# A change to a kernel

A Trainium2 kernel in raw Bass. Each change is traced through the code before it is run; then its result is given, and at the end why.

## The inputs

From the reference program:

~~~python
D_MODEL = 1024
BATCH = 1
SEQ = 256
DEPTH = 1
MLA_HEADS = 8
MLA_NOPE_DIM = 64
MLA_ROPE_DIM = 32
MLA_QK_DIM = MLA_NOPE_DIM + MLA_ROPE_DIM
MLA_V_DIM = 64
MLA_Q_LORA = 256
MLA_KV_LORA = 128
MLA_WIDTH = MLA_HEADS * MLA_V_DIM
MOBA_HEADS = 8
MOBA_HEAD_DIM = 64
MOBA_BLOCK = 256
MOBA_TOPK = 3
MOBA_WIDTH = MOBA_HEADS * MOBA_HEAD_DIM
MIX_WIDTH = MLA_WIDTH + MOBA_WIDTH
IN_SPLITS = [
    MLA_Q_LORA,
    MLA_Q_LORA + MLA_KV_LORA,
    MLA_Q_LORA + MLA_KV_LORA + MLA_ROPE_DIM,
    MLA_Q_LORA + MLA_KV_LORA + MLA_ROPE_DIM + MOBA_WIDTH,
    MLA_Q_LORA + MLA_KV_LORA + MLA_ROPE_DIM + 2 * MOBA_WIDTH,
]
IN_WIDTH = MLA_Q_LORA + MLA_KV_LORA + MLA_ROPE_DIM + 3 * MOBA_WIDTH
ROPE_THETA = 10000.0
NORM_EPS = 1e-6
ATTN_Q_BLOCK = 128
MOBA_Q_CHUNK = 16
N_GROUPS = 4
EXPERTS_PER_GROUP = 8
N_EXPERTS = N_GROUPS * EXPERTS_PER_GROUP
EXPERT_TOPK = 2
EXPERT_HIDDEN = 256
MOE_ROW_BLOCK = 256
kernel_name = 'hymba_style_mla_moba_hiermoe_block'
def setup_inputs(seed: int = 0) -> dict:
    key = jax.random.key(seed)
    ks = jax.random.split(key, 32)
    f32 = jnp.float32
    L = DEPTH
    def dense(k, shape, fan_in):
        return jax.random.normal(k, shape, f32) * fan_in ** -0.5
    def gain(k, n):
        return 1.0 + 0.02 * jax.random.normal(k, (L, n), f32)
    return {
        'x': jax.random.normal(ks[0], (BATCH, SEQ, D_MODEL), f32),
        'attn_norm_g': gain(ks[1], D_MODEL),
        'w_in': dense(ks[2], (L, D_MODEL, IN_WIDTH), D_MODEL),
        'mla_q_lat_g': gain(ks[3], MLA_Q_LORA),
        'w_q_up': dense(ks[4], (L, MLA_Q_LORA, MLA_HEADS * MLA_QK_DIM), MLA_Q_LORA),
        'mla_kv_lat_g': gain(ks[5], MLA_KV_LORA),
        'w_kv_up': dense(ks[6], (L, MLA_KV_LORA, MLA_HEADS * (MLA_NOPE_DIM + MLA_V_DIM)), MLA_KV_LORA),
        'mla_q_head_g': gain(ks[7], MLA_QK_DIM),
        'mla_k_head_g': gain(ks[8], MLA_QK_DIM),
        'moba_q_head_g': gain(ks[9], MOBA_HEAD_DIM),
        'moba_k_head_g': gain(ks[10], MOBA_HEAD_DIM),
        'out_norm_mla_g': gain(ks[11], MLA_WIDTH),
        'out_norm_moba_g': gain(ks[12], MOBA_WIDTH),
        'w_out': dense(ks[13], (L, MIX_WIDTH, D_MODEL), MIX_WIDTH),
        'ffn_norm_g': gain(ks[14], D_MODEL),
        'w_router_group': dense(ks[15], (L, D_MODEL, N_GROUPS), D_MODEL),
        'b_router_group': 0.01 * jax.random.normal(ks[16], (L, N_GROUPS), f32),
        'w_router_expert': dense(ks[17], (L, D_MODEL, N_EXPERTS), D_MODEL),
        'b_router_expert': 0.01 * jax.random.normal(ks[18], (L, N_EXPERTS), f32),
        'w_gate': dense(ks[19], (L, N_EXPERTS, D_MODEL, EXPERT_HIDDEN), D_MODEL),
        'w_up': dense(ks[20], (L, N_EXPERTS, D_MODEL, EXPERT_HIDDEN), D_MODEL),
        'w_down': dense(ks[21], (L, N_EXPERTS, EXPERT_HIDDEN, D_MODEL), EXPERT_HIDDEN),
    }
def setup_inputs(seed=0):
    import zlib
    import numpy as np
    out = dict(_drawn_inputs(seed))
    spreads = {}
    factors = {'mla_q_lat_g': 4.153,
     'mla_q_head_g': 4.225,
     'mla_k_head_g': 3.032,
     'moba_q_head_g': 4.926,
     'moba_k_head_g': 3.533,
     'out_norm_mla_g': 3.508,
     'out_norm_moba_g': 3.921,
     'ffn_norm_g': 2.683,
     'b_router_group': 8.0,
     'b_router_expert': 5.717}
    for name, (base, spread) in spreads.items():
        noise = np.random.default_rng([zlib.crc32(name.encode()), seed]).standard_normal(out[name].shape)
        drawn = base * np.exp(spread * noise) if base else spread * noise
        out[name] = jnp.asarray(drawn.astype(out[name].dtype))
    for name, factor in factors.items():
        out[name] = (out[name] * factor).astype(out[name].dtype)
    return out
~~~

## The kernel

This version passes the check below. Parts that the changes do not touch are left out, as marked.

~~~python
from contextlib import ExitStack
import numpy as np
import concourse.bass as bass
from concourse import mybir
P = 128
S = 256
NT = S // P
D = 1024
KT = D // P
H = 8
NOPE, RD, QK = 64, 32, 96
DH = 64
QL, KVL = 256, 128
IN_W = QL + KVL + RD + 3 * H * DH
C0 = QL + KVL + RD
NG, EPG = 4, 8
NE = NG * EPG
HID = 256
C = 32
EB = P // C
NB = NE // EB
OVC = S // C - 1
OVB = 2 * S // C // EB
OFF = 1000.0
EPS = 1e-6
NEG = -1.0e30
SLOT = 3 * KT * HID
KEY = S
# ... lines 29 to 31 left out
ALU = mybir.AluOpType
ACT = mybir.ActivationFunctionType
AX = mybir.AxisListType
CI, CM, CR, CS = 0, 128, 256, 384
CONST_W = CS + C
ROPE_W = 2 * DH + 2 * RD
def shape_constants():
# ... lines 39 to 43 left out
    c[:, CS:CS + C] = np.tile(np.eye(C), (P // C, 1))
# ... lines 45 to 51 left out
def layer(nc, a, out):
    with ExitStack() as ctx:
        def sb(name, shape, dt=F32):
            return ctx.enter_context(nc.sbuf_tensor(name, shape, dt))
        def sem(name):
            return ctx.enter_context(nc.semaphore(name))
        ring = sb("ring", [P, EB * SLOT])
        w_in = ring[:, EB * SLOT - KT * IN_W:EB * SLOT].rearrange("p (k n) -> p k n", k=KT)
# ... lines 60 to 64 left out
        actT = sb("actT", [P, KT, S])
        hn = actT[:, :, :].rearrange("p k n -> p (k n)").rearrange("p (t k n) -> p t k n", t=NT, k=KT)
        const = sb("const", [P, CONST_W])
        ident = const[:, CI:CI + P]
        rope = sb("rope", [P, NT, ROPE_W])
        zone = sb("zone", [P, 2 * H * QK + 2 * H * QK + H * P + NT * C0 + NT * H * DH + NT * H * P + 2 * H * DH])
        z0 = 0
        def in_zone(n):
            nonlocal z0
            z0 += n
            return zone[:, z0 - n:z0]
# ... lines 76 to 84 left out
        mq = sb("mq", [P, NT, H * DH])
# ... lines 86 to 105 left out
        gf = sb("gf", [P, KT])
        go = sb("go", [P, KT])
        gql = sb("gql", [P, 2])
        gkvl = sb("gkvl", [P, 1])
        g_row = sb("g_row", [P, 2 * QK + 2 * DH])
        b_row = sb("b_row", [P, NG + NE])
# ... lines 112 to 117 left out
        eps = sb("eps", [P, 1])
        ones = sb("ones", [P, P])
        st = sb("st", [P, 160])
# ... lines 121 to 124 left out
        rt = mq[:, :, :].rearrange("p t n -> p (t n)")
# ... lines 126 to 133 left out
        W = NE * OVC
# ... lines 135 to 140 left out
        def scratch_of(lo, n):
            return rt[:, lo:lo + NT * n].rearrange("p (t n) -> p t n", t=NT)
# ... lines 143 to 156 left out
        assert z0 <= zone.shape[1]
        zeros = y_sb[:, 0:256].bitcast(BF16)
        ov = mk_flat[:, 616:616 + 3 * P]
        there, place = [rt[:, 384 + n * W:384 + (n + 1) * W] for n in range(2)]
        scratch = ka_flat[:, 3 * W + OVB * P:4 * W + OVB * P]
        B = [ctx.enter_context(nc.psum_tensor(f"bank{i}", [P, 512], F32)) for i in range(8)]
        names = """const_in gains_in wup_in wout_in wr_in setup pool_const tables
            gx_in x_rt rx_ready xT_done actT_ready proj_done raw_ready lat_rt latn_ready latT_done latT_ready
            lift_done raw2_ready mv_ready sq_done red_done rt_done swap_done heads_ready headT_done headT_act headT_dve
            score_done max_ready exp_done pT_done pT_even pT_odd pv_done o_ready o_rt oT_done mixT_ready
            outp_done x1b_ready x1_ready x1_rt hT_done h2T_ready logit_done hn_ready lg_ready r_exp r_max rank_in rank_done
            key_ready keybc_done keybc_ready hot_ready gath_done xg_ready up_done u_ready fold_done sil_ready g_ready
            down_done y_dve y_act back_ready scat_done weight_ready nb_ready ovk_ready ovt_done ov_ready y_out
# ... lines 170 to 183 left out
        def ms_h(u):
            return st_h[:, 16 * u:16 * u + 8]
        def r_h(u):
            return st_h[:, 16 * u + 8:16 * u + 16]
        UNITS = [("mq", 0), ("mk", 0), ("mq", 1), ("mk", 1), ("qa", 0), ("ka", 0), ("qa", 1), ("ka", 1)]
        RAW = {("mq", 0): 3, ("mq", 1): 4, ("mk", 0): 5, ("mk", 1): 6}
        RAW2 = {("qa", 0): 2, ("ka", 0): 4, ("qa", 1): 6, ("ka", 1): 8}
        def wait_raw(eng, unit):
            if unit in RAW:
                eng.wait_ge(s["raw_ready"], RAW[unit])
            else:
                eng.wait_ge(s["raw2_ready"], RAW2[unit])
        class Steps:
            def __init__(self, eng, name):
                self.eng, self.sem, self.n = eng, s[name], 0
            def __call__(self, ins):
                self.n += 1
                ins.then_inc(self.sem, 1)
                self.eng.wait_ge(self.sem, self.n)
        def load_expert(eng, i, e):
            base = i * SLOT
            n = KT * HID
            for j, w in enumerate((a["w_gate"], a["w_up"])):
                eng.dma_start(ring[:, base + j * n:base + (j + 1) * n],
                              w[0, e].rearrange("(p k) n -> p (k n)", k=KT)).then_inc(gu_in[i], 16)
        def load_down(eng, i, e):
            base = i * SLOT + 2 * KT * HID
            eng.dma_start(ring[:, base:base + 2 * D].rearrange("p (j n) -> p j n", j=2),
                          a["w_down"][0, e].rearrange("(j p) n -> p j n", j=2)).then_inc(dn_in[i], 16)
        TURNS = [(u, 0) for u in range(4)] + [(u, n) for u in range(4, 8) for n in range(2)]
        def turn_of(n):
            u, half = TURNS[n]
            kind, t = UNITS[u]
            full = {"mq": mqT, "mk": mkT, "qa": qaT, "ka": kaT}[kind]
            w = P if kind[0] == "m" else QK
            return u, half, full[0:w, 4 * half:4 * half + 4, t * P:(t + 1) * P], (6, 2, 7, 3)[n] if n < 4 else 7
        def head_turned(eng, n):
            _, _, dst, bank = turn_of(n)
            eng.wait_ge(s["headT_done"], n + 1)
            copy = eng.tensor_copy if n % 2 else eng.copy
            copy(dst, B[bank][0:dst.shape[0], :].rearrange("p (h s) -> p h s", h=4)).then_inc(s[("headT_act", "headT_dve")[n % 2]], 1)
        def head_pT(eng, h):
            eng.wait_ge(s["pT_done"], h + 1)
            if h >= 3:
                eng.wait_ge(s["pv_done"], h - 2)
            copy = eng.copy if h % 2 else eng.tensor_copy
            copy(pT_sb[:, h % 3, :], B[2 + h % 2][:, 0:3 * P]).then_inc(s[("pT_even", "pT_odd")[h % 2]], 1)
        block = ctx.enter_context(nc.Block())
        @block.sync
        def _(sp):
            sp.dma_start(x_sb[:, 0, :], a["x"][0, 0:P, :]).then_inc(x_in[0], 16)
            sp.dma_start(const[:, :], a["consts"]).then_inc(s["const_in"], 16)
            sp.dma_start(x_sb[:, 1, :], a["x"][0, P:2 * P, :]).then_inc(x_in[1], 16)
            sp.dma_start(gx[:, :], a["attn_norm_g"][0].rearrange("(p k) -> p k", k=KT)).then_inc(s["gx_in"], 16)
            w = a["w_in"][0].rearrange("(p k) n -> p k n", k=KT)
            for k in range(KT):
                sp.dma_start(w_in[:, k, :], w[:, k, :]).then_inc(win_in[k], 16)
            sp.dma_start(wup[:, 0:2 * H * QK], a["w_q_up"][0].rearrange("(p k) n -> p (k n)", k=2)).then_inc(s["wup_in"], 16)
            sp.dma_start(w_kvup, a["w_kv_up"][0]).then_inc(s["wup_in"], 16)
            for g in range(2):
                sp.dma_start(w_out[:, 4 * g:4 * g + 4, :], a["w_out"][0, 512 * g:512 * g + 512, :].rearrange("(p k) n -> p k n", k=4)).then_inc(s["wout_in"], 16)
            sp.wait_ge(s["proj_done"], 8)
            for i in (2, 3):
                load_expert(sp, i, i - 2)
                load_down(sp, i, i - 2)
            sp.wait_ge(s["headT_done"], 4)
            for dst, src in ((w_r[:, :, 0:NG], a["w_router_group"]), (w_r[:, :, NG:], a["w_router_expert"])):
                sp.dma_start(dst, src[0].rearrange("(p k) n -> p k n", k=KT)).then_inc(s["wr_in"], 16)
            sp.wait_ge(s["pv_done"], 2 * H)
            for x in range(2):
                for j, w in enumerate((a["w_gate"], a["w_up"])):
                    sp.dma_start(spares[x][:, j * KT * HID:(j + 1) * KT * HID], w[0, EB + x].rearrange("(p k) n -> p (k n)", k=KT)).then_inc(gu_spare[x], 16)
                sp.dma_start(spare_down[x], a["w_down"][0, EB + x].rearrange("(j p) n -> p j n", j=2)).then_inc(dn_spare[x], 16)
            sp.wait_ge(s["outp_done"], 8)
            for i in (0, 1):
                load_expert(sp, i, i + 2)
                load_down(sp, i, i + 2)
            def reload(i, last, e):
                sp.wait_ge(s["up_done"], last + 1)
                load_expert(sp, i, e)
                sp.wait_ge(s["down_done"], last + 1)
                load_down(sp, i, e)
            for last, (i, e) in enumerate(((2, EB + 2), (3, EB + 3), (0, 2 * EB), (1, 2 * EB + 1))):
                reload(i, last, e)
            with sp.Fori(2, NB - 1) as b:
                for i in (2, 3):
                    reload(i, EB * b - EB + i, EB * b + i)
                for i in (0, 1):
                    reload(i, EB * b + i, EB * b + EB + i)
            for i in (2, 3):
                reload(i, EB * (NB - 2) + i, EB * (NB - 1) + i)
            sp.wait_ge(s["nb_ready"], 1)
            n_ov = sp.value_load(nb_i[0:1, 0:1], min_val=0, max_val=OVB)
            with sp.If(n_ov > 0):
                sp.wait_ge(s["ov_ready"], 1)
                with sp.Fori(0, n_ov) as v:
                    for i in range(EB):
                        e = sp.value_load(eid_i[0:1, bass.ds(EB * v + i, 1)], min_val=0, max_val=NE - 1)
                        sp.wait_ge(s["up_done"], EB * v + EB * NB - EB + i + 1)
                        for j, w in enumerate((a["w_gate"], a["w_up"])):
                            sp.dma_start(ring[:, i * SLOT + j * KT * HID:i * SLOT + (j + 1) * KT * HID],
                                         w[0].rearrange("e (p k) n -> p e (k n)", k=KT)[:, bass.ds(e, 1), :]).then_inc(gu_in[i], 16)
                        sp.wait_ge(s["down_done"], EB * v + EB * NB - EB + i + 1)
                        sp.dma_start(down_w[i], a["w_down"][0].rearrange("e (j p) n -> p (e j) n", j=2)[:, bass.ds(2 * e, 2), :]).then_inc(dn_in[i], 16)
            for t in range(NT):
                for hf in range(2):
                    sp.wait_ge(s["y_out"], 2 * t + hf + 1)
                    sp.dma_start(out[0, t * P:(t + 1) * P, 512 * hf:512 * hf + 512], staged[:, t, 512 * hf:512 * hf + 512]).then_inc(s["y_stored"], 16)
            sp.wait_ge(s["y_stored"], 16 * 4)
        @block.gpsimd
        def _(pool):
            step = Steps(pool, "pool_step")
            gains = [(gql[:, :], a["mla_q_lat_g"][0].rearrange("(p k) -> p k", k=2)),
                     (gkvl[:, :], a["mla_kv_lat_g"][0].rearrange("(p k) -> p k", k=1)),
                     (g_row[:, 0:QK], a["mla_q_head_g"].to_broadcast([P, QK])),
                     (g_row[:, QK:2 * QK], a["mla_k_head_g"].to_broadcast([P, QK])),
                     (g_row[:, 2 * QK:2 * QK + DH], a["moba_q_head_g"].to_broadcast([P, DH])),
                     (g_row[:, 2 * QK + DH:], a["moba_k_head_g"].to_broadcast([P, DH])),
                     (go[:, 0:4], a["out_norm_mla_g"][0].rearrange("(p k) -> p k", k=4)),
                     (go[:, 4:8], a["out_norm_moba_g"][0].rearrange("(p k) -> p k", k=4)),
                     (gf[:, :], a["ffn_norm_g"][0].rearrange("(p k) -> p k", k=KT)),
                     (b_row[:, 0:NG], a["b_router_group"].to_broadcast([P, NG])),
                     (b_row[:, NG:], a["b_router_expert"].to_broadcast([P, NE])),
                     (rope[:, :, :], a["rope"].rearrange("(t p) n -> p t n", p=P))]
            for dst, src in gains:
                pool.dma_start(dst, src).then_inc(s["gains_in"], 16)
            pool.wait_ge(s["gains_in"], 16 * 12)
            gq, gk = g_row[:, 0:QK], g_row[:, QK:2 * QK]
            for n, g in enumerate((g_row[:, 2 * QK:2 * QK + DH], g_row[:, 2 * QK + DH:])):
                for t in range(NT):
                    pool.tensor_tensor(tc_m[:, n, t, :], rope[:, t, 0:DH], g, ALU.mult)
                    for h0, h1 in ((0, DH // 2), (DH // 2, 0)):
                        pool.tensor_tensor(ts_m[:, n, t, h0:h0 + DH // 2], rope[:, t, DH + h0:DH + h0 + DH // 2],
# ... lines 317 to 326 left out
            for u, (kind, t) in enumerate(UNITS):
# ... lines 328 to 330 left out
                if kind in ("mq", "mk"):
# ... lines 332 to 338 left out
                    pool.wait_ge(s["sq_done"], u + 1)
                    pool.tensor_tensor(x, x, tc_m[:, n, t, :].unsqueeze(1).to_broadcast([P, H, DH]), ALU.mult).then_inc(s["swap_done"], 1)
                elif kind == "qa":
                    x = qa[:, t, :].rearrange("p (h d) -> p h d", h=H)
# ... lines 343 to 347 left out
                    pool.wait_ge(s["sq_done"], u + 1)
                    pool.tensor_tensor(x, x, tc_a[:, 0, t, :].unsqueeze(1).to_broadcast([P, H, QK]), ALU.mult).then_inc(s["swap_done"], 1)
                else:
                    for h0, h1 in ((0, RD // 2), (RD // 2, 0)):
# ... lines 352 to 355 left out
                    pool.tensor_tensor(ka[:, t, :].rearrange("p (h d) -> p h d", h=H)[:, :, 0:NOPE],
                                       kva[:, t, :].rearrange("p (h d) -> p h d", h=H)[:, :, 0:NOPE],
                                       tc_a[:, 1, t, 0:NOPE].unsqueeze(1).to_broadcast([P, H, NOPE]), ALU.mult).then_inc(s["swap_done"], 1)
            pool.wait_ge(s["headT_done"], len(TURNS))
            pool.iota(slot_row[:, 0:NB, :].rearrange("p b (i c) -> p (b i) c", c=C), [[KEY, NE], [1, C]], base=0,
                      channel_multiplier=0, allow_small_or_imprecise_dtypes=True)
# ... lines 362 to 374 left out
            for i in range(EB):
                ap = ov_pick[:, :, C * i:C * i + C]
                ins = pool.affine_select(out=ap, in_=ap, compare_op=ALU.not_equal, fill=1.0, base=-i,
                                         pattern=[[-EB, OVB], [0, C]], channel_multiplier=1)
            ins.then_inc(s["pool_const"], 1)
        @block.scalar
        def _(act):
            step = Steps(act, "act_step")
            act.wait_ge(s["setup"], 1)
            step(act.activation(st[:, 156:157], eps[:, 0:1], ACT.Sqrt))
            for t in range(NT):
# ... lines 386 to 388 left out
                step(ins)
            act.activation(ms_x, ms_x, ACT.Sqrt, bias=eps[:, 0:1]).then_inc(s["x_rt"], 1)
            act.wait_ge(s["rx_ready"], 1)
            def projected(dst, bank, t):
                return act.activation(dst, bank, ACT.Copy, scale=r_x[:, t:t + 1])
            for t in range(NT):
# ... lines 395 to 399 left out
                step(act.activation(sq[:, t, QL + KVL:C0], lat[:, t, QL + KVL:C0], ACT.Square, scale=QK ** -0.5,
                                    accum_out=ms_pe[:, t:t + 1]))
            act.activation(st_l[:, 0:4], st_l[:, 0:4], ACT.Sqrt, bias=eps[:, 0:1]).then_inc(s["lat_rt"], 1)
            for t in range(NT):
                act.wait_ge(s["proj_done"], 3 + t)
                projected(mq[:, t, :], B[6 + t][:, :], t).then_inc(s["raw_ready"], 1)
            def square(u):
                kind, t = UNITS[u]
                if u >= 2:
                    act.wait_ge(s["red_done"], u - 1)
                d = DH if kind[0] == "m" else QK
                x = {"mq": mq, "mk": mk, "qa": qa, "ka": kva}[kind][:, t, :].rearrange("p (h d) -> p h d", h=H)
                w = NOPE if kind == "ka" else d
                wait_raw(act, (kind, t))
                act.activation(sq[:, u % 2, 0:H * w].rearrange("p (h d) -> p h d", h=H), x[:, :, 0:w], ACT.Square,
                               scale=d ** -0.5).then_inc(s["sq_done"], 1)
            def root(u):
                act.wait_ge(s["red_done"], u + 1)
                act.activation(ms_h(u), ms_h(u), ACT.Sqrt, bias=eps[:, 0:1]).then_inc(s["rt_done"], 1)
            square(0)
            for t in range(NT):
# ... lines 421 to 430 left out
            for n, (dst, bank) in enumerate(lifted):
                act.wait_ge(s["lift_done"], n + 1)
                t, hf = n // 4, n % 2
                w = H * QK // 2 if dst is qa else 512
                act.copy(dst[:, t, hf * w:hf * w + w], B[bank][:, 0:w]).then_inc(s["raw2_ready"], 1)
                if n == 3:
                    square(4)
                    square(5)
                    root(4)
                    root(5)
            square(6)
            square(7)
            root(6)
            root(7)
            for t in range(NT):
                act.wait_ge(s["proj_done"], 7 + t)
                projected(mv[:, t, :], B[4 + t][:, :], t).then_inc(s["mv_ready"], 1)
            step(act.activation(st[:, 156:157], eps[:, 0:1], ACT.Exp))
            head_turned(act, 0)
            head_turned(act, 2)
            def group_squares(g):
                for t in range(NT):
                    act.wait_ge(s["o_ready"], (3 + t, 1 + t)[g])
                    act.activation(junk[:, t, :], xn[:, t, 4 * g:4 * g + 4, :].rearrange("p k n -> p (k n)"),
                                   ACT.Square, scale=512 ** -0.5, accum_out=ms_o[:, t, g:g + 1]).then_inc(s["act_sq"], 1)
            for i in range(2 * H + 3):
# ... lines 457 to 459 left out
                    if i >= 4:
                        act.wait_ge(s["pT_done"], i - 3)
                    for t in range(NT):
                        ins = act.activation(p_sb[:, i % 4, t * P:(2 * t + 1) * P], s_sb[:, i % 3, t * P:(2 * t + 1) * P],
                                             ACT.Exp, bias=nmx[:, i, t:t + 1], scale=scale, accum_out=rsum[:, t, i:i + 1])
                    ins.then_inc(s["exp_done"], 1)
                if i < 8 and i % 2 == 0:
                    head_turned(act, 4 + i)
                if i >= 3 and (i - 3) % 2:
                    head_pT(act, i - 3)
                if i == H + 6:
                    group_squares(1)
            step(act.activation(st[:, 156:157], eps[:, 0:1], ACT.Sqrt))
            group_squares(0)
            act.wait_ge(s["act_sq"], 4)
            act.activation(st_o[:, 0:4], st_o[:, 0:4], ACT.Sqrt, bias=eps[:, 0:1]).then_inc(s["o_rt"], 1)
            for t in range(NT):
                act.wait_ge(s["x1_ready"], 2 * t + 2)
                ins = act.activation(x_sb[:, t, :], xn[:, t, :, :].rearrange("p k n -> p (k n)"), ACT.Square, scale=D ** -0.5,
                                     accum_out=ms_f[:, t:t + 1])
                step(ins)
                act.activation(ms_f[:, t:t + 1], ms_f[:, t:t + 1], ACT.Sqrt, bias=eps[:, 0:1]).then_inc(s["x1_rt"], 1)
            step(act.activation(st[:, 156:157], eps[:, 0:1], ACT.Exp))
            act.wait_ge(s["logit_done"], 2)
# ... lines 484 to 495 left out
            def key_rows():
                for n in range(2):
                    act.wait_ge(s["keybc_done"], n + 1)
                    ins = act.copy(key_bc[:, 2 * n:2 * n + 2, :, :].rearrange("p a t n -> p (a t n)"), B[(7, 4)[n]][:, :])
                ins.then_inc(s["keybc_ready"], 1)
            def outputs_down(b, i, first):
                act.wait_ge(s["down_done"], EB * b + i + 1)
                if i == 0 and not first:
                    act.wait_ge(s["scat_done"], 4 * b)
                for q in (2, 3):
                    ins = act.copy(y_sb[C * i:C * i + C, 256 * q:256 * q + 256], B[7][C * q:C * q + C, 0:256])
                ins.then_inc(s["y_act"], 1)
# ... lines 508 to 531 left out
        def _(pe_):
            pe_.wait_ge(s["const_in"], 16)
            for t in range(NT):
                pe_.wait_ge(x_in[t], 16)
# ... lines 536 to 544 left out
                for c in range(2):
                    for t in range(NT):
                        ins = pe_.matmul(B[4 + 2 * c + t][:, 0:col[c + 1] - col[c]], actT[:, k, t * P:(t + 1) * P],
                                         w_in[:, k, col[c]:col[c + 1]], start=(k == 0), stop=(k == KT - 1))
                        if k == KT - 1:
                            ins.then_inc(s["proj_done"], 1)
            def project(c, banks):
                for t in range(NT):
                    for k in range(KT):
                        ins = pe_.matmul(B[banks[t]][:, :], actT[:, k, t * P:(t + 1) * P],
                                         w_in[:, k, col[c]:col[c + 1]], start=(k == 0), stop=(k == KT - 1))
                    ins.then_inc(s["proj_done"], 1)
            project(2, (0, 1))
            pe_.wait_ge(s["latn_ready"], 1)
            for k in range(2):
                for t in range(NT):
                    ins = pe_.transpose(B[2][:, k * S + t * P:k * S + (t + 1) * P], latn[:, t, k, :], ident)
            ins.then_inc(s["latT_done"], 1)
            for t in range(NT):
                ins = pe_.transpose(B[3][:, t * P:(t + 1) * P], latn[:, t, 2, :], ident)
            ins.then_inc(s["latT_done"], 1)
            pe_.wait_ge(s["latT_ready"], 2)
            pe_.wait_ge(s["wup_in"], 32)
            for t in range(NT):
                pe_.wait_ge(s["raw_ready"], (2, 4)[t])
# ... lines 570 to 574 left out
                if t:
                    pe_.wait_ge(s["raw_ready"], 6)
                for hf in range(2):
                    pe_.matmul(B[(2, 0)[t] + hf][:, :], latT[:, 2, t * P:(t + 1) * P], w_kvup[:, 512 * hf:512 * hf + 512],
                               start=True, stop=True).then_inc(s["lift_done"], 1)
            pe_.wait_ge(s["raw2_ready"], 2)
            project(3, (4, 5))
            def head_turn(n):
                u, half, dst, bank = turn_of(n)
                kind, t = UNITS[u]
                pe_.wait_ge(s["heads_ready"], u + 1)
                if n == 0:
                    pe_.wait_ge(s["raw2_ready"], 8)
                if n >= 5:
                    pe_.wait_ge(s[("headT_dve", "headT_act")[n % 2]], (n + 1) // 2)
                if n == 4:
                    pe_.wait_ge(s["headT_act"], 2)
                src = {"mq": mq, "mk": mk, "qa": qa, "ka": ka}[kind][:, t, :].rearrange("p (h d) -> p h d", d=dst.shape[0])
                for j in range(4):
                    ins = pe_.transpose(B[bank][0:dst.shape[0], j * P:(j + 1) * P], src[:, 4 * half + j, :], ident)
                ins.then_inc(s["headT_done"], 1)
            for n in range(4):
                head_turn(n)
            pe_.wait_ge(s["mv_ready"], 2)
            pe_.wait_ge(s["headT_act"], 2)
            pe_.wait_ge(s["headT_dve"], 2)
            score_bank = (0, 1, 6)
            def scores(h):
                if h >= 3:
                    pe_.wait_ge(s["max_ready"], h - 2)
                if h == H:
                    pe_.wait_ge(s["headT_act"], 6)
                    pe_.wait_ge(s["headT_dve"], 6)
                if h < H:
                    p0 = 64 * (h % 2)
                    q, k = mqT[p0:p0 + DH, h // 2, :], mkT[p0:p0 + DH, h // 2, :]
                else:
                    q, k = qaT[0:QK, h - H, :], kaT[0:QK, h - H, :]
                for t in range(NT):
                    ins = pe_.matmul(B[score_bank[h % 3]][:, t * P:(2 * t + 1) * P], q[:, t * P:(t + 1) * P], k[:, 0:(t + 1) * P], start=True, stop=True)
                ins.then_inc(s["score_done"], 1)
            def turn(h):
                pe_.wait_ge(s["exp_done"], h + 1)
                if h >= 2:
                    pe_.wait_ge(s[("pT_even", "pT_odd")[h % 2]], h // 2)
                for j in range(3):
                    ins = pe_.transpose(B[2 + h % 2][:, j * P:(j + 1) * P], p_sb[:, h % 4, j * P:(j + 1) * P], ident)
                ins.then_inc(s["pT_done"], 1)
            def values(h):
                pe_.wait_ge(s[("pT_even", "pT_odd")[h % 2]], h // 2 + 1)
                g, hh = h // H, h % H
                v = [mv[:, t, DH * hh:DH * hh + DH] if g == 0 else kva[:, t, P * hh + NOPE:P * hh + P] for t in range(NT)]
                if h == H:
                    pe_.wait_ge(s["o_ready"], 1)
                o = [B[((4, 5), (7, 4))[g][t]][:, DH * hh:DH * hh + DH] for t in range(NT)]
                pe_.matmul(o[0], pT_sb[:, h % 3, 0:P], v[0], start=True, stop=True)
                pe_.matmul(o[1], pT_sb[:, h % 3, P:2 * P], v[0], start=True, stop=False)
                pe_.matmul(o[1], pT_sb[:, h % 3, 2 * P:3 * P], v[1], start=False, stop=True).then_inc(s["pv_done"], 1)
            def output_turn(n, bank):
                g, t = 1 - n // 2, n % 2
                for k in range(4):
                    ins = pe_.transpose(B[bank][:, k * P:(k + 1) * P], xn[:, t, 4 * g + k, :], ident)
                ins.then_inc(s["oT_done"], 1)
            for i in range(2 * H + 5):
                if i < 2 * H:
                    scores(i)
                if 3 <= i < 2 * H + 3:
                    turn(i - 3)
                if i >= 5:
                    values(i - 5)
                if i < 8:
                    head_turn(4 + i)
                if i == H + 6:
                    pe_.wait_ge(s["o_ready"], 2)
                    output_turn(0, 5)
                if i == H + 8:
                    pe_.wait_ge(s["mixT_ready"], 1)
                    output_turn(1, 5)
            pe_.wait_ge(s["wout_in"], 32)
            def project_out(g, t, banks):
                for hf in range(2):
                    for k in range(4 * g, 4 * g + 4):
                        ins = pe_.matmul(B[banks[hf]][:, :], actT[:, k, t * P:(t + 1) * P], w_out[:, k, 512 * hf:512 * hf + 512],
                                         start=(k == 4 * g), stop=(k == 4 * g + 3))
                    ins.then_inc(s["outp_done"], 1)
# ... lines 660 to 673 left out
            for t in range(NT):
                pe_.wait_ge(s["x1_ready"], 2 * t + 2)
                for hf in range(2):
                    for k in range(4):
                        ins = pe_.transpose(B[((0, 1), (6, 5))[t][hf]][:, k * P:(k + 1) * P], xn[:, t, 4 * hf + k, :], ident)
                    ins.then_inc(s["hT_done"], 1)
            pe_.wait_ge(s["wr_in"], 32)
            for t in range(NT):
                pe_.wait_ge(s["h2T_ready"], 2 * t + 2)
# ... lines 683 to 690 left out
            pe_.matmul(B[2][:, 2 * NE:3 * NE], ones[:, :], m01[:, 0, :], start=True, stop=False)
            pe_.matmul(B[2][:, 2 * NE:3 * NE], ones[:, :], m01[:, 1, :], start=False, stop=True).then_inc(s["rank_done"], 1)
            acc = [[B[2 * t + hf] for hf in range(2)] for t in range(NT)]
            def gather(part):
                for k in range(4):
                    for t in range(NT):
                        ins = pe_.matmul(B[5 - part][:, k * P:(k + 1) * P], hn[:, t, 4 * part + k, :], hot[:, t, :],
                                         start=(t == 0), stop=(t == NT - 1))
                ins.then_inc(s["gath_done"], 1)
# ... lines 700 to 703 left out
            def key_rows():
                pe_.wait_ge(s["key_ready"], 1)
                pe_.wait_ge(s["weight_ready"], 1)
                for n in range(2):
# ... lines 708 to 711 left out
                    ins.then_inc(s["keybc_done"], 1)
                pe_.wait_ge(s["setup"], 2)
                for t in range(NT):
                    for hf in range(2):
# ... lines 716 to 735 left out
            def fold(n, first):
                pe_.wait_ge(s["u_ready"], n + 1)
                if not first:
                    pe_.wait_ge(s["g_ready"], n)
                for c in range(4):
                    ins = pe_.matmul(B[6][:, C * c:C * c + C], u_sb[:, P * c:P * c + P], const[:, CS:CS + C], start=True, stop=True)
                ins.then_inc(s["fold_done"], 1)
# ... lines 743 to 762 left out
            def scatter(b):
                pe_.wait_ge(s["y_dve"], EB * b + EB)
                pe_.wait_ge(s["y_act"], EB * b + EB)
                pe_.wait_ge(s["back_ready"], b + 1)
                for t in range(NT):
                    for hf in range(2):
                        ins = pe_.matmul(acc[t][hf][:, :], back[:, t * P:(t + 1) * P], y_sb[:, 512 * hf:512 * hf + 512],
                                         start=False, stop=False, skip_group_check=True)
                        ins.then_inc(s["scat_done"], 1)
# ... lines 772 to 802 left out
            with pe_.If(n_ov > 0):
# ... lines 804 to 806 left out
                for b in range(OVB):
                    pe_.matmul(B[6][:, b:b + 1], ov_pick[:, b, :], ov[:, P:P + 1], start=True, stop=True)
                pe_.matmul(B[6][:, P:P + EB * OVB], ov[:, 2 * P:3 * P], const[:, CI:CI + EB * OVB], start=True, stop=True).then_inc(s["ovt_done"], 1)
                with pe_.Fori(0, n_ov) as v:
                    batch(v + NB, gathered=False, ahead=False)
        @block.vector
        def _(dve):
            step = Steps(dve, "dve_step")
            dve.memset(eps[:, :], EPS)
            dve.memset(ones[:, :], 1.0).then_inc(s["setup"], 1)
            def turned(n, gain, bank, done, t, k, ready):
                dve.wait_ge(s[done], n + 1)
                dve.tensor_tensor(actT[:, k:k + 4, t * P:(t + 1) * P], B[bank][:, :].rearrange("p (k n) -> p k n", k=4),
                                  gain[:, k:k + 4].unsqueeze(2).to_broadcast([P, 4, P]), ALU.mult).then_inc(s[ready], 1)
            def permuted(x):
                return x.rearrange("p (n k) -> p k n", k=KT)
            dve.wait_ge(s["gx_in"], 16)
            for n in range(4):
                turned(n, gx, n, "xT_done", n // 2, 4 * (n % 2), "actT_ready")
            dve.wait_ge(s["x_rt"], 1)
            dve.reciprocal(r_x, ms_x).then_inc(s["rx_ready"], 1)
            dve.wait_ge(s["gains_in"], 16 * 12)
            dve.wait_ge(s["lat_rt"], 1)
            step(dve.reciprocal(st_l[:, 4:8], st_l[:, 0:4]))
            for t in range(NT):
                dve.tensor_scalar(latn[:, t, 0:2, :], lat[:, t, 0:QL].rearrange("p (n k) -> p k n", k=2), r_l[:, t, 0:1], None, ALU.mult)
                ins = dve.tensor_scalar(latn[:, t, 2, :], lat[:, t, QL:QL + KVL], r_l[:, t, 1:2], None, ALU.mult)
            ins.then_inc(s["latn_ready"], 1)
            def head_norm(u):
                kind, t = UNITS[u]
                d = DH if kind[0] == "m" else QK
                w = NOPE if kind == "ka" else d
                dve.wait_ge(s["sq_done"], u + 1)
                ins = dve.tensor_reduce(ms_h(u), sq[:, u % 2, 0:H * w].rearrange("p (h d) -> p h d", h=H), AX.X, ALU.add)
                if kind == "ka":
                    step(ins)
                    ins = dve.tensor_scalar(ms_h(u), ms_h(u), ms_pe[:, t:t + 1], None, ALU.add)
                ins.then_inc(s["red_done"], 1)
            def head_scale(u):
# ... lines 846 to 858 left out
                    x = ka[:, t, :].rearrange("p (h d) -> p h d", h=H)
                    dve.tensor_copy(x[:, :, NOPE:QK], pe[:, t, 0, :].unsqueeze(1).to_broadcast([P, H, RD]))
                    d = QK
                step(dve.reciprocal(r_h(u), ms_h(u)))
                dve.tensor_tensor(x, x, r_h(u).unsqueeze(2).to_broadcast([P, H, d]), ALU.mult).then_inc(s["heads_ready"], 1)
            head_norm(0)
            for n, (lo, gain) in enumerate(((0, gql), (2, gkvl))):
                dve.wait_ge(s["latT_done"], n + 1)
                m = 2 - n
                dve.tensor_tensor(latT[:, lo:lo + m, :], B[2 + n][:, 0:m * S].rearrange("p (k n) -> p k n", k=m),
                                  gain[:, :].unsqueeze(2).to_broadcast([P, m, S]), ALU.mult).then_inc(s["latT_ready"], 1)
            head_norm(1)
            for u in range(len(UNITS)):
# ... lines 872 to 874 left out
            def mask_max(h):
                scale = (DH if h < H else QK) ** -0.5
                dve.wait_ge(s["score_done"], h + 1)
                if h >= 3:
                    dve.wait_ge(s["exp_done"], h - 2)
                tri = const[:, CM:CM + P]
                sc, dst = B[(0, 1, 6)[h % 3]], s_sb[:, h % 3, :]
                dve.tensor_tensor_reduce(dst[:, 0:P], sc[:, 0:P], tri, 1.0, NEG, ALU.add, ALU.max, mx[:, h, 0:1])
                step(dve.tensor_tensor_reduce(dst[:, P:3 * P], sc[:, P:3 * P], wide_mask(), 1.0, NEG, ALU.add, ALU.max, mx[:, h, 1:2]))
                dve.tensor_scalar(nmx[:, h, :], mx[:, h, :], -scale, None, ALU.mult).then_inc(s["max_ready"], 1)
            def wide_mask():
                return rt[:, 768:1024]
            def outputs(g):
                dve.wait_ge(s["pv_done"], H * g + H)
                step(dve.reciprocal(rsum[:, :, H * g:H * g + H], rsum[:, :, H * g:H * g + H]))
                for t in range(NT):
                    dve.tensor_tensor(xn[:, t, 4 * (1 - g):4 * (1 - g) + 4, :].rearrange("p k (h q) -> p k h q", h=H),
                                      B[((4, 5), (7, 4))[g][t]][:, :].rearrange("p (h q k) -> p k h q", h=H, k=4),
                                      rsum[:, t, H * g:H * g + H].unsqueeze(1).unsqueeze(3).to_broadcast([P, 4, H, DH // 4]),
                                      ALU.mult).then_inc(s["o_ready"], 1)
            head_turned(dve, 1)
            head_turned(dve, 3)
            dve.memset(wide_mask()[:, 0:P], 0.0)
            step(dve.tensor_copy(wide_mask()[:, P:2 * P], const[:, CM:CM + P]))
            for i in range(2 * H + 3):
                if i < 2 * H:
                    mask_max(i)
                if i < 8 and i % 2:
                    head_turned(dve, 4 + i)
                if i >= 3 and (i - 3) % 2 == 0:
# ... lines 905 to 910 left out
            outputs(1)
            def add_group(g, t, banks, first):
                for hf in range(2):
                    dve.wait_ge(s["outp_done"], first + hf + 1)
                    x = x_sb[:, t, 512 * hf:512 * hf + 512]
                    if g == 1:
                        dve.scalar_tensor_tensor(out=x, in0=B[banks[hf]][:, :], scalar=r_o[:, t, 1:2], in1=x,
                                                 op0=ALU.mult, op1=ALU.add).then_inc(s["x1b_ready"], 1)
                    else:
                        dve.wait_ge(s["x1b_ready"], 2 * t + hf + 1)
                        dve.scalar_tensor_tensor(out=xn[:, t, :, 64 * hf:64 * hf + 64], in0=permuted(B[banks[hf]][:, :]),
                                                 scalar=r_o[:, t, 0:1], in1=permuted(x), op0=ALU.mult, op1=ALU.add).then_inc(s["x1_ready"], 1)
# ... lines 923 to 934 left out
            step(dve.reciprocal(r_f, ms_f))
            dve.memset(zeros, 0.0).then_inc(s["setup"], 1)
            dve.memset(glog[:, :, NG:], NEG)
            dve.wait_ge(s["pool_const"], 1)
            for t in range(NT):
                dve.wait_ge(s["logit_done"], t + 1)
# ... lines 941 to 944 left out
            def both(make):
                make(0)
                step(make(1))
# ... lines 948 to 979 left out
            def one_hot(b):
                row = slot_row[:, bass.ds(b, 1), :].rearrange("p b n -> p (b n)")
                for t in range(NT):
                    dve.tensor_scalar(hot[:, t, :], row, key_w[:, 0, t:t + 1], None, ALU.is_equal)
                return row
            def one_hot_add(row):
                for t in range(NT):
                    ins = dve.scalar_tensor_tensor(out=hot[:, t, :], in0=row, scalar=key_w[:, 1, t:t + 1], in1=hot[:, t, :],
                                                   op0=ALU.is_equal, op1=ALU.add)
                ins.then_inc(s["hot_ready"], 1)
# ... lines 990 to 992 left out
            def gathered_out(part, value):
                dve.wait_ge(s["gath_done"], value)
                dve.tensor_tensor(xg[:, 4 * part:4 * part + 4, :], B[5 - part][:, :].rearrange("p (k n) -> p k n", k=4),
                                  gf[:, 4 * part:4 * part + 4].unsqueeze(2).to_broadcast([P, 4, P]), ALU.mult).then_inc(s["xg_ready"], 1)
# ... lines 997 to 1036 left out
            def product(n, first):
                dve.wait_ge(s["sil_ready"], n + 1)
                if not first:
                    dve.wait_ge(s["down_done"], n)
                dve.tensor_tensor(gT, sil.rearrange("p (j n) -> p j n", j=2), B[6][:, 2 * C:4 * C].rearrange("p (j n) -> p j n", j=2),
                                  ALU.mult).then_inc(s["g_ready"], 1)
            def outputs_up(b, i):
                dve.wait_ge(s["down_done"], EB * b + i + 1)
                for q in (0, 1):
                    ins = dve.tensor_copy(y_sb[C * i:C * i + C, 256 * q:256 * q + 256], B[7][C * q:C * q + C, 0:256])
                ins.then_inc(s["y_dve"], 1)
# ... lines 1048 to 1095 left out
_SHAPES = "x attn_norm_g w_in mla_q_lat_g w_q_up mla_kv_lat_g w_kv_up mla_q_head_g mla_k_head_g moba_q_head_g moba_k_head_g out_norm_mla_g out_norm_moba_g w_out ffn_norm_g w_router_group b_router_group w_router_expert b_router_expert w_gate w_up w_down".split()
def kernel(**inputs):
    import concourse.bacc as bacc
    from concourse.bass_utils import run_bass_kernel_spmd
    nc = bacc.Bacc("TRN2", target_bir_lowering=False, num_devices=1)
    arrays = {n: np.ascontiguousarray(inputs[n]) for n in _SHAPES}
    arrays["consts"], arrays["rope"] = shape_constants()
    arrays = {f"in_{n}": v for n, v in arrays.items()}
    aps = {n[3:]: nc.dram_tensor(n, v.shape, mybir.dt.from_np(v.dtype), kind="ExternalInput").ap() for n, v in arrays.items()}
    out = nc.dram_tensor("y", (1, S, D), F32, kind="ExternalOutput").ap()
    layer(nc, aps, out)
    r = run_bass_kernel_spmd(nc, [arrays], core_ids=[0])
    return r.results[0]["y"]
~~~

## The check

Each version is built for the chip and then run in the instruction-level simulator with its race detector on. The run must end, and the outputs must be finite and agree with the reference within bounds. A version can fail by a data race, a semaphore race, a deadlock, NaN or inf, wrong values, a read of memory that it has not written, or a refusal by the build. The simulator fills memory that was never written with NaN and refuses most reads of bytes that still belong to an earlier tile.

## Change 1, to the kernel above

~~~diff
--- before.py
+++ after.py
@@ -160,7 +160,7 @@
         there, place = [rt[:, 384 + n * W:384 + (n + 1) * W] for n in range(2)]
         scratch = ka_flat[:, 3 * W + OVB * P:4 * W + OVB * P]
         B = [ctx.enter_context(nc.psum_tensor(f"bank{i}", [P, 512], F32)) for i in range(8)]
-        names = """const_in gains_in wup_in wout_in wr_in setup pool_const tables
+        names = """const_in rope_in lat_gains_in late_gains_in wup_in wout_in wr_in setup pool_const tables
             gx_in x_rt rx_ready xT_done actT_ready proj_done raw_ready lat_rt latn_ready latT_done latT_ready
             lift_done raw2_ready mv_ready sq_done red_done rt_done swap_done heads_ready headT_done headT_act headT_dve
             score_done max_ready exp_done pT_done pT_even pT_odd pv_done o_ready o_rt oT_done mixT_ready
@@ -235,13 +235,28 @@
             sp.dma_start(const[:, :], a["consts"]).then_inc(s["const_in"], 16)
             sp.dma_start(x_sb[:, 1, :], a["x"][0, P:2 * P, :]).then_inc(x_in[1], 16)
             sp.dma_start(gx[:, :], a["attn_norm_g"][0].rearrange("(p k) -> p k", k=KT)).then_inc(s["gx_in"], 16)
+            between = {1: [(rope[:, :, :], a["rope"].rearrange("(t p) n -> p t n", p=P), "rope_in"),
+                           (g_row[:, 2 * QK:2 * QK + DH], a["moba_q_head_g"].to_broadcast([P, DH]), "rope_in"),
+                           (g_row[:, 2 * QK + DH:], a["moba_k_head_g"].to_broadcast([P, DH]), "rope_in")],
+                       3: [(g_row[:, 0:QK], a["mla_q_head_g"].to_broadcast([P, QK]), "rope_in"),
+                           (g_row[:, QK:2 * QK], a["mla_k_head_g"].to_broadcast([P, QK]), "rope_in")],
+                       5: [(gql[:, :], a["mla_q_lat_g"][0].rearrange("(p k) -> p k", k=2), "lat_gains_in"),
+                           (gkvl[:, :], a["mla_kv_lat_g"][0].rearrange("(p k) -> p k", k=1), "lat_gains_in")]}
             w = a["w_in"][0].rearrange("(p k) n -> p k n", k=KT)
             for k in range(KT):
                 sp.dma_start(w_in[:, k, :], w[:, k, :]).then_inc(win_in[k], 16)
+                for dst, src, signal in between.get(k, ()):
+                    sp.dma_start(dst, src).then_inc(s[signal], 16)
             sp.dma_start(wup[:, 0:2 * H * QK], a["w_q_up"][0].rearrange("(p k) n -> p (k n)", k=2)).then_inc(s["wup_in"], 16)
             sp.dma_start(w_kvup, a["w_kv_up"][0]).then_inc(s["wup_in"], 16)
             for g in range(2):
                 sp.dma_start(w_out[:, 4 * g:4 * g + 4, :], a["w_out"][0, 512 * g:512 * g + 512, :].rearrange("(p k) n -> p k n", k=4)).then_inc(s["wout_in"], 16)
+            for dst, src in ((go[:, 0:4], a["out_norm_mla_g"][0].rearrange("(p k) -> p k", k=4)),
+                             (go[:, 4:8], a["out_norm_moba_g"][0].rearrange("(p k) -> p k", k=4)),
+                             (gf[:, :], a["ffn_norm_g"][0].rearrange("(p k) -> p k", k=KT)),
+                             (b_row[:, 0:NG], a["b_router_group"].to_broadcast([P, NG])),
+                             (b_row[:, NG:], a["b_router_expert"].to_broadcast([P, NE]))):
+                sp.dma_start(dst, src).then_inc(s["late_gains_in"], 16)
             sp.wait_ge(s["proj_done"], 8)
             for i in (2, 3):
                 load_expert(sp, i, i - 2)
@@ -293,21 +308,7 @@
         @block.gpsimd
         def _(pool):
             step = Steps(pool, "pool_step")
-            gains = [(gql[:, :], a["mla_q_lat_g"][0].rearrange("(p k) -> p k", k=2)),
-                     (gkvl[:, :], a["mla_kv_lat_g"][0].rearrange("(p k) -> p k", k=1)),
-                     (g_row[:, 0:QK], a["mla_q_head_g"].to_broadcast([P, QK])),
-                     (g_row[:, QK:2 * QK], a["mla_k_head_g"].to_broadcast([P, QK])),
-                     (g_row[:, 2 * QK:2 * QK + DH], a["moba_q_head_g"].to_broadcast([P, DH])),
-                     (g_row[:, 2 * QK + DH:], a["moba_k_head_g"].to_broadcast([P, DH])),
-                     (go[:, 0:4], a["out_norm_mla_g"][0].rearrange("(p k) -> p k", k=4)),
-                     (go[:, 4:8], a["out_norm_moba_g"][0].rearrange("(p k) -> p k", k=4)),
-                     (gf[:, :], a["ffn_norm_g"][0].rearrange("(p k) -> p k", k=KT)),
-                     (b_row[:, 0:NG], a["b_router_group"].to_broadcast([P, NG])),
-                     (b_row[:, NG:], a["b_router_expert"].to_broadcast([P, NE])),
-                     (rope[:, :, :], a["rope"].rearrange("(t p) n -> p t n", p=P))]
-            for dst, src in gains:
-                pool.dma_start(dst, src).then_inc(s["gains_in"], 16)
-            pool.wait_ge(s["gains_in"], 16 * 12)
+            pool.wait_ge(s["rope_in"], 16 * 5)
             gq, gk = g_row[:, 0:QK], g_row[:, QK:2 * QK]
             for n, g in enumerate((g_row[:, 2 * QK:2 * QK + DH], g_row[:, 2 * QK + DH:])):
                 for t in range(NT):
@@ -442,10 +443,11 @@
             square(7)
             root(6)
             root(7)
-            for t in range(NT):
+            step(act.activation(st[:, 156:157], eps[:, 0:1], ACT.Exp))
+            def moba_v(t):
                 act.wait_ge(s["proj_done"], 7 + t)
                 projected(mv[:, t, :], B[4 + t][:, :], t).then_inc(s["mv_ready"], 1)
-            step(act.activation(st[:, 156:157], eps[:, 0:1], ACT.Exp))
+            moba_v(0)
             head_turned(act, 0)
             head_turned(act, 2)
             def group_squares(g):
@@ -463,6 +465,8 @@
                         ins = act.activation(p_sb[:, i % 4, t * P:(2 * t + 1) * P], s_sb[:, i % 3, t * P:(2 * t + 1) * P],
                                              ACT.Exp, bias=nmx[:, i, t:t + 1], scale=scale, accum_out=rsum[:, t, i:i + 1])
                     ins.then_inc(s["exp_done"], 1)
+                if i == 1:
+                    moba_v(1)
                 if i < 8 and i % 2 == 0:
                     head_turned(act, 4 + i)
                 if i >= 3 and (i - 3) % 2:
@@ -548,13 +552,14 @@
                                          w_in[:, k, col[c]:col[c + 1]], start=(k == 0), stop=(k == KT - 1))
                         if k == KT - 1:
                             ins.then_inc(s["proj_done"], 1)
-            def project(c, banks):
-                for t in range(NT):
-                    for k in range(KT):
-                        ins = pe_.matmul(B[banks[t]][:, :], actT[:, k, t * P:(t + 1) * P],
-                                         w_in[:, k, col[c]:col[c + 1]], start=(k == 0), stop=(k == KT - 1))
+            def project(c, t, bank, k0=0, k1=KT):
+                for k in range(k0, k1):
+                    ins = pe_.matmul(B[bank][:, :], actT[:, k, t * P:(t + 1) * P], w_in[:, k, col[c]:col[c + 1]],
+                                     start=(k == 0), stop=(k == KT - 1))
+                if k1 == KT:
                     ins.then_inc(s["proj_done"], 1)
-            project(2, (0, 1))
+            for t in range(NT):
+                project(2, t, t)
             pe_.wait_ge(s["latn_ready"], 1)
             for k in range(2):
                 for t in range(NT):
@@ -578,7 +583,7 @@
                     pe_.matmul(B[(2, 0)[t] + hf][:, :], latT[:, 2, t * P:(t + 1) * P], w_kvup[:, 512 * hf:512 * hf + 512],
                                start=True, stop=True).then_inc(s["lift_done"], 1)
             pe_.wait_ge(s["raw2_ready"], 2)
-            project(3, (4, 5))
+            project(3, 0, 4)
             def head_turn(n):
                 u, half, dst, bank = turn_of(n)
                 kind, t = UNITS[u]
@@ -595,10 +600,11 @@
                 ins.then_inc(s["headT_done"], 1)
             for n in range(4):
                 head_turn(n)
-            pe_.wait_ge(s["mv_ready"], 2)
+            project(3, 1, 5, 0, 2)
             pe_.wait_ge(s["headT_act"], 2)
             pe_.wait_ge(s["headT_dve"], 2)
             score_bank = (0, 1, 6)
+            V_SLICES = ((2, 4), (4, 6), (6, KT))
             def scores(h):
                 if h >= 3:
                     pe_.wait_ge(s["max_ready"], h - 2)
@@ -640,8 +646,12 @@
                     scores(i)
                 if 3 <= i < 2 * H + 3:
                     turn(i - 3)
+                if i == 5:
+                    pe_.wait_ge(s["mv_ready"], 2)
                 if i >= 5:
                     values(i - 5)
+                if i < len(V_SLICES):
+                    project(3, 1, 5, *V_SLICES[i])
                 if i < 8:
                     head_turn(4 + i)
                 if i == H + 6:
@@ -825,7 +835,6 @@
                 turned(n, gx, n, "xT_done", n // 2, 4 * (n % 2), "actT_ready")
             dve.wait_ge(s["x_rt"], 1)
             dve.reciprocal(r_x, ms_x).then_inc(s["rx_ready"], 1)
-            dve.wait_ge(s["gains_in"], 16 * 12)
             dve.wait_ge(s["lat_rt"], 1)
             step(dve.reciprocal(st_l[:, 4:8], st_l[:, 0:4]))
             for t in range(NT):
@@ -862,6 +871,7 @@
                 step(dve.reciprocal(r_h(u), ms_h(u)))
                 dve.tensor_tensor(x, x, r_h(u).unsqueeze(2).to_broadcast([P, H, d]), ALU.mult).then_inc(s["heads_ready"], 1)
             head_norm(0)
+            dve.wait_ge(s["lat_gains_in"], 16 * 2)
             for n, (lo, gain) in enumerate(((0, gql), (2, gkvl))):
                 dve.wait_ge(s["latT_done"], n + 1)
                 m = 2 - n
@@ -883,7 +893,7 @@
                 step(dve.tensor_tensor_reduce(dst[:, P:3 * P], sc[:, P:3 * P], wide_mask(), 1.0, NEG, ALU.add, ALU.max, mx[:, h, 1:2]))
                 dve.tensor_scalar(nmx[:, h, :], mx[:, h, :], -scale, None, ALU.mult).then_inc(s["max_ready"], 1)
             def wide_mask():
-                return rt[:, 768:1024]
+                return rope[:, :, :].rearrange("p t n -> p (t n)")[:, 0:2 * P]
             def outputs(g):
                 dve.wait_ge(s["pv_done"], H * g + H)
                 step(dve.reciprocal(rsum[:, :, H * g:H * g + H], rsum[:, :, H * g:H * g + H]))
@@ -892,10 +902,11 @@
                                       B[((4, 5), (7, 4))[g][t]][:, :].rearrange("p (h q k) -> p k h q", h=H, k=4),
                                       rsum[:, t, H * g:H * g + H].unsqueeze(1).unsqueeze(3).to_broadcast([P, 4, H, DH // 4]),
                                       ALU.mult).then_inc(s["o_ready"], 1)
+            dve.wait_ge(s["late_gains_in"], 16 * 5)
+            dve.memset(wide_mask()[:, 0:P], 0.0)
+            step(dve.tensor_copy(wide_mask()[:, P:2 * P], const[:, CM:CM + P]))
             head_turned(dve, 1)
             head_turned(dve, 3)
-            dve.memset(wide_mask()[:, 0:P], 0.0)
-            step(dve.tensor_copy(wide_mask()[:, P:2 * P], const[:, CM:CM + P]))
             for i in range(2 * H + 3):
                 if i < 2 * H:
                     mask_max(i)
~~~

### Trace

1. The diff in order.
- Names: `gains_in` gives way to `rope_in`, `lat_gains_in` and `late_gains_in`.
- SP: twelve small loads (`rope`, `g_row`, `gql`, `gkvl`, `go`, `gf`, `b_row`) move to its queue, some between `w_in` slices.
- Pool: its loads go; it waits `rope_in` 80.
- ACT: the Exp preload comes before `moba_v(0)`; `moba_v(1)` moves to loop trip 1.
- PE: `project` is resliced. `project(3, 1, 5)` is cut into k 0-2, 2-4, 4-6 and 6-8. The `mv_ready` wait moves to i == 5.
- DVE: the `gains_in` wait is replaced by `lat_gains_in` 32 and `late_gains_in` 80. `wide_mask` moves from `rt[:, 768:1024]` to `rope` and is written before `head_turned(dve, 1)`.

2. Do the semaphore totals match? `between[1]` has three entries on `rope_in` and `between[3]` has two: 5 × 16 = 80. `between[5]` has two on `lat_gains_in`: 32. The late tuple has five: 80. The trips k = 1, 3, 5 all lie in `range(KT)` with KT = 8. Each wait asks for the full total, so no partial mix of completions can meet it. This matches the Trainium skill's DMA page: only the full count means that the data landed.

3. Are all twelve destinations still loaded, and legally on SP? `gql`, `gkvl`, four `g_row` parts, two `go` parts, `gf`, two `b_row` parts and `rope` make twelve. All are plain fp32 copies with no cast or accumulate, so the DMA page's table permits SP. The variable `w` is assigned after `between` and not clobbered by the inner loop.

4. Which readers relied on the removed waits? Pool reads `rope` and `g_row` in the table code, below its `rope_in` wait. DVE reads `gql` and `gkvl` in the `latT` loop, just below the `lat_gains_in` wait. The latn code before it reads only `lat` and `r_l`. `gf` is read in `gathered_out`, which runs after the attention loop and thus after `late_gains_in`. The printed lines show no reader of `go` or `b_row`; output normalisation and logits follow attention in the program. Nothing printed reads a gain too early.

5. Is the new mask inside `rope`? `ROPE_W` = 128 + 64 = 192, so the flattened row is 384 words. The slice 0:256 fits, and both halves of 128 are written before the first `mask_max`: a memset to 0.0 and a copy from `const`, with a step wait behind the copy. DVE works in order, and the step lets the copy finish before the reduction reads it.

6. Can that write overtake a Pool read of `rope`? Pool reads it to form `tc_m`, `ts_m` and their `a` counterparts, then uses the tables in all eight units and increments `swap_done` on each. The write on DVE stands after the loop over `UNITS`, where `head_scale` scales x in place, the same x that Pool modified. Its wait lines are left out, yet heads 6 and 7 need Pool's product. Pool's table work precedes units 0 to 7 on one FIFO queue, and each core finishes its share in order. Thus a completed unit implies that the earlier `rope` reads are over. A later Pool read of `rope` is not printed: the units name `tc_m` and `tc_a`.

7. Is accumulation in bank 5 kept across the slices? Slice (0, 2) follows `head_turn(3)`; only k = 0 has start. Trip 0: `scores(0)` writes bank 0, slice (2, 4) goes to bank 5, `head_turn(4)` to bank 7. Trip 1: bank 1, slice (4, 6), bank 7. Trip 2: bank 6, slice (6, 8) with stop at k = 7, bank 7. `turn(0)` at trip 3 uses bank 2. By the PSUM page, start clears bits only in the bank that it writes, so bank 5's partial sum survives. The k ranges cover 0..7 once.

8. Was bank 5 free at slice 0? The `raw2_ready` 2 wait still stands ahead of `project(3, 0, 4)` and earlier covered both banks at the same place. `head_turn(0)` also waits `raw2_ready` 8, meaning every lift was copied out. Closed by that 8.

9. Numbering of `proj_done`: 4 from the first pass, 5 and 6 from `project(2, t, t)`, 7 from `project(3, 0, 4)`, and 8 only when `k1 == KT`, at trip 2. `moba_v(0)` waits 7 and `moba_v(1)` waits 8. SP's wait of 8 guards the reload of ring slots 2 and 3, which cover 12288..24575, while `w_in` starts at 24576 - 15616 = 8960. The last `w_in` read carries increment 8, so the experts cannot overwrite live weights.

10. Could ACT at trip 1 and PE at trip 2 wait on each other? ACT trip 0: exp 0, then `head_turned(act, 4)`, making `headT_act` 3. ACT trip 1: exp 1, then waits `proj_done` 8. PE must issue `head_turn(4)` (needs `headT_act` 2), `scores(1)`, `head_turn(5)` (n = 5: `headT_act` 3, given at ACT trip 0), `scores(2)` (no max wait below h = 3), and slice (6, 8). None needs ACT beyond trip 0. `head_turn(6)` needs `headT_dve` 3 and comes after the increment; DVE supplies it at trip 1 once `headT_done` is 6. DVE trip 3 needs exp 0 only. No cycle.

11. Do PE's accesses still respect mv and the output banks? `values(0)` runs at i = 5, behind `mv_ready` 2, so both `mv` halves are written and banks 4 and 5 evacuated. Before that, no PE instruction in the loop touches bank 4. The removed wait before the scores guarded nothing else visible: bank 6 and banks 2, 3, 7 are covered by `headT_act` 2 and `headT_dve` 2.

12. Do the delayed reads of `actT`, `w_in` and `r_x` meet an overwrite? `actT` is next written after `oT_done`, from trip H + 6 = 14, later on PE than slice (6, 8). `r_x` is read by ACT at trip 1; the unprinted aliases of `st` and of ring words 8960..12287 cannot be fully checked. SP reloads ring slot 1 only after `outp_done` 8. No printed line writes either early.

13. The new waits on DVE: `late_gains_in` depends on SP loads issued before SP's first semaphore wait, so it always arrives. The Exp preload on ACT writes only `st[:, 156:157]`, after `root(7)`; the following Copy reads other columns.

14. Weighing: counts, bank use, wait order and sizes all close. The riskiest new access is the mask write over `rope`, closed by Pool's in-order table work ahead of its `swap_done` increments and the heads that consume them. Residual risk lies in unprinted aliases and readers. The version is expected to pass.

Verdict before the run: it passes the check (chance of passing: 85 in 100).

### Result

The version passed the check.

## Why change 1 passed

A near version failed with a data race:

~~~text
RaceCondition: Single-core race (core 0)
WRITE(mq) without proper synchronization with prior op READ(mq) which is PE instruction #101, but this WRITE is only synchronized with PE instructions through #82.
Prior Instruction I-983 :  PE Matmult out=[dt.float32@bank7_set+256:[[512, 128], [1, 128]]] in=[dt.float32@const_set:[[416, 128], [1, 128]], dt.float32@mq_set+768:[[1024, 128], [1, 128]]] start_tensor_calc=True stop_tensor_calc=True is_transpose=True tile_size=(128, 128) tile_position=(0, 0) 
Current Instruction I-2235 : DVE Memset wait:S[late_gains_in]>=80 out=[dt.float32@mq_set+768:[[1024, 128], [1, 128]]] mode=Const constant=0 
~~~

From that version to this one:

~~~diff
--- before.py
+++ after.py
@@ -894,5 +894,5 @@
                 dve.tensor_scalar(nmx[:, h, :], mx[:, h, :], -scale, None, ALU.mult).then_inc(s["max_ready"], 1)
             def wide_mask():
-                return rt[:, 768:1024]
+                return rope[:, :, :].rearrange("p t n -> p (t n)")[:, 0:2 * P]
             def outputs(g):
                 dve.wait_ge(s["pv_done"], H * g + H)
~~~

The easiest place to break is the early mask write. This change places the memset and copy of `wide_mask()` ahead of `head_turned(dve, 1)` and `head_turned(dve, 3)`. The latter waits `headT_done` 4, and in the kernel before the change that wait stood in front of the write.

The near version kept `return rt[:, 768:1024]`, and `rt` is `mq` flattened. Words 768 to 1023 are columns 256 to 511 of `mq[:, 1, :]`. The message names a PE transpose reading `mq_set+768` into bank 7. That is `head_turn(2)`, j = 2: unit `("mq", 1)`, bank 7, offset 512 + 256. The DVE memset waited only on `late_gains_in` at that point and was ordered with PE only through #82, while the read is #101.

The passing version returns words 0 to 255 of `rope`, which no head transpose reads. They fit in the row of 2 × 192 = 384 words. Ahead of the mask write, `rope` has in the printed code no other reader than Pool's table code, which precedes Pool's eight `swap_done` increments. The DVE wait on those is likely in the partly left out `head_scale`. The deciding rule, that a write needs an order against earlier reads of the same bytes, comes from the message. The chip itself was not run.

The trace in hindsight. Step 6 decided it: it took the mask write over `rope` as the risk and followed Pool's table reads to the heads that consume its products. It rested on the left-out waits of `head_scale`, and the simulator's pass supports that reading. The trace did not ask what the old place in `mq` would have met.

Step 10 is false in "DVE trip 3 needs exp 0 only". `mask_max(3)` waits `score_done` 4 as well as `exp_done` 1, and that trip's `head_turned(dve, 7)` waits `headT_done` 8; `head_turn(7)` in turn needs `headT_act` 4, from ACT trip 2. No cycle follows.

Step 12 left unprinted aliases open, and steps 4 and 8 relied on partly hidden code. The pass settles these for the simulator only.

To carry over. When a scratch write is moved ahead of waits in a raw semaphore kernel, list every engine and DMA that still reads or writes the aliased bytes and check that a wait or an explicit drain left before the write covers each one. If the scratch also moves to another buffer, repeat the check for that buffer's readers.
